# A change to a kernel

A Trainium2 kernel in raw Bass. Each change is traced through the code before it is run; then its result is given, and at the end why.

## The inputs

From the reference program:

~~~python
D_MODEL = 1024
BATCH = 1
SEQ = 2048
DEPTH = 1
DEC_BATCH = 8
DEC_SEQ = 1
PAST_LEN = 16384
PAGE_SIZE = 128
ML_HEADS = 4
ML_DK = D_MODEL // 8
ML_DV = D_MODEL // 8
ML_WIDTH = ML_HEADS * ML_DV
ML_QK_WIDTH = ML_HEADS * ML_DK
ML_CHUNK = 128
CM_HEADS = 4
CM_HEAD_DIM = D_MODEL // 8
CM_WIDTH = CM_HEADS * CM_HEAD_DIM
CM_CHUNK = 128
MIX_WIDTH = ML_WIDTH + CM_WIDTH
IN_SIZES = (ML_QK_WIDTH, ML_QK_WIDTH, ML_WIDTH, ML_WIDTH, ML_HEADS, ML_HEADS, CM_WIDTH, CM_WIDTH)
N_IN = sum(IN_SIZES)
D_FF = -(-8 * D_MODEL // (3 * 256)) * 256
N_MOD = 6
EPS = 1e-6
kernel_name = "hybrid_mlstm_chunkmlp_decode_step"
_drawn_inputs = setup_inputs
def setup_inputs(seed: int = 0) -> dict:
    key = jax.random.key(seed)
    ks = jax.random.split(key, 24)
    f = jnp.float32
    nrm = lambda k_, s: jax.random.normal(k_, s, f)
    inp = {}
    inp['x_prompt'] = nrm(ks[0], (BATCH, SEQ, D_MODEL))
    inp['x_sample'] = nrm(ks[1], (DEC_BATCH, DEC_SEQ, D_MODEL))
    inp['c_prompt'] = nrm(ks[2], (BATCH, D_MODEL))
    inp['c_sample'] = nrm(ks[3], (DEC_BATCH, D_MODEL))
    inp['state_mlstm_C'] = 0.5 * nrm(ks[4], (DEPTH, DEC_BATCH, ML_HEADS, ML_DV, ML_DK))
    inp['state_mlstm_n'] = 0.5 * nrm(ks[5], (DEPTH, DEC_BATCH, ML_HEADS, ML_DK))
    inp['state_mlstm_m'] = nrm(ks[6], (DEPTH, DEC_BATCH, ML_HEADS))
    inp['w_ada'] = nrm(ks[7], (DEPTH, D_MODEL, N_MOD * D_MODEL)) * D_MODEL ** -0.5
    inp['b_ada'] = 0.02 * nrm(ks[8], (DEPTH, N_MOD * D_MODEL))
    inp['g_norm1'] = 1.0 + 0.05 * nrm(ks[9], (DEPTH, D_MODEL))
    inp['w_in'] = nrm(ks[10], (DEPTH, D_MODEL, N_IN)) * D_MODEL ** -0.5
    f_bias = jnp.broadcast_to(jnp.linspace(3.0, 6.0, ML_HEADS, dtype=f), (DEPTH, ML_HEADS))
    i_bias = 0.1 * nrm(ks[11], (DEPTH, ML_HEADS))
    inp['b_gate'] = jnp.concatenate([i_bias, f_bias + 0.05 * nrm(ks[12], (DEPTH, ML_HEADS))], axis=-1)
    inp['g_mlstm_head'] = 1.0 + 0.05 * nrm(ks[13], (DEPTH, ML_HEADS, ML_DV))
    inp['ln_v_g'] = 1.0 + 0.05 * nrm(ks[14], (DEPTH, CM_HEADS, CM_HEAD_DIM))
    inp['ln_v_b'] = 0.02 * nrm(ks[15], (DEPTH, CM_HEADS, CM_HEAD_DIM))
    inp['w_s'] = nrm(ks[16], (DEPTH, CM_HEADS, CM_CHUNK, CM_CHUNK)) * CM_CHUNK ** -0.5
    inp['b_s'] = 1.0 + 0.1 * nrm(ks[17], (DEPTH, CM_HEADS, CM_CHUNK))
    inp['w_out'] = nrm(ks[18], (DEPTH, MIX_WIDTH, D_MODEL)) * MIX_WIDTH ** -0.5
    inp['g_norm2'] = 1.0 + 0.05 * nrm(ks[19], (DEPTH, D_MODEL))
    inp['w_gate_up'] = nrm(ks[20], (DEPTH, D_MODEL, 2 * D_FF)) * D_MODEL ** -0.5
    inp['w_down'] = nrm(ks[21], (DEPTH, D_FF, D_MODEL)) * D_FF ** -0.5
    inp['g_final'] = 1.0 + 0.05 * nrm(ks[22], (D_MODEL,))
    return inp
def setup_inputs(seed=0):
    import zlib
    import numpy as np
    out = dict(_drawn_inputs(seed))
    spreads = {}
    factors = {'g_mlstm_head': 4.37, 'ln_v_b': 2.856}
    for name, (base, spread) in spreads.items():
        noise = np.random.default_rng([zlib.crc32(name.encode()), seed]).standard_normal(out[name].shape)
        drawn = base * np.exp(spread * noise) if base else spread * noise
        out[name] = __import__('jax').numpy.asarray(drawn.astype(out[name].dtype))
    for name, factor in factors.items():
        out[name] = (out[name] * factor).astype(out[name].dtype)
    return out
~~~

## The kernel

This version passes the check below. Parts that the changes do not touch are left out, as marked.

~~~python
from contextlib import ExitStack
import concourse.bass as bass
from concourse import mybir
F32 = mybir.dt.float32
F32R = mybir.dt.float32r
BF16 = mybir.dt.bfloat16
ALU = mybir.AluOpType
ACT = mybir.ActivationFunctionType
AX = mybir.AxisListType
P = 128
D = 1024
KT = D // P
SEQ = 2048
BLK = 512
NBLK = SEQ // BLK
TT = BLK // P
H = 4
HW = H * P
NB = 8
# ... lines 20 to 22 left out
FT = DFF // P
N_IN = 6 * HW + 2 * H
Q0, K0, V0, O0, GATE0 = 0, HW, 2 * HW, 3 * HW, 4 * HW
U0 = GATE0 + 2 * H
S0 = U0 + HW
EPS = 1e-6
QSCALE = float(P) ** -0.5
MASKED = -1.0e30
IN_COLS = [c0 + P * i for c0 in (V0, K0, Q0, S0, O0, U0) for i in range(H)]
N_WIN = len(IN_COLS)
# ... lines 33 to 37 left out
ND = len(DOWN_K)
NSLAB = S_DOWN + ND * KT
# ... lines 40 to 45 stand in the diff
    def __init__(self, sem, per=0, before=0):
        self.sem, self.per, self.before = sem, per, before
    def at(self, blk, n):
        return blk * self.per + (self.before + n)
def hybrid_step(nc, x_prompt, x_sample, c_prompt, c_sample, state_C, state_n, state_m, w_ada, b_ada,
# ... lines 51 to 54 left out
    with ctx:
        base = 16512
        def place(name, shape, dt, at):
            return nc.alloc_sbuf_tensor_at(name, shape, dt, offset=base + at)
# ... lines 59 to 68 left out
        act_hi, U = new("act_hi", [P, FT, BLK], F32R)
        act_lo, _ = new("act_lo", [P, FT, BLK], F32R)
        x_sb, X = new("x_sb", [P, TT, D], F32)
        x1, X1 = new("x1", [P, TT, D], F32)
        work, WK = new("work", [P, 4, BLK], F32)
        raw, _ = new("raw", [P, 2, KT, P], F32)
        w_hi, WH = new("w_hi", [P, 2, KT, P], F32R)
        w_lo, WL = new("w_lo", [P, 2, KT, P], F32R)
        kb = 1024
# ... lines 78 to 96 left out
        CT, _ = new("CT", [P, H, P], F32)
        NT, _ = new("NT", [P, H], F32)
        modS, _ = new("modS", [P, 4, KT, NB], F32)
        xsT, _ = new("xsT", [P, KT, NB], F32)
        s_mix, _ = new("s_mix", [P, 2 * H, 2, NB], F32R)
# ... lines 102 to 109 left out
        ident, _ = new("ident", [P, P], F32)
# ... lines 111 to 113 left out
        prmT, _ = new("prmT", [P, NPR], F32)
# ... lines 115 to 118 left out
        onerow, _ = new("onerow", [P, P], F32)
# ... lines 120 to 127 left out
        WD, _ = new("WD", [P, TT, H], F32)
        dd, _ = new("dd", [P, 4, H], F32)
        SS, _ = new("SS", [P, TT, H], F32)
# ... lines 131 to 133 left out
        MV, _ = new("MV", [P, TT, H, 2], F32)
# ... lines 135 to 153 left out
        s_y = beside("s_y", [D])
        assert s_off[0] <= TT * D * 4
        stage = place("stage", [P, 4, KT * 512], F32, U)
# ... lines 157 to 187 stand in the diff
        T = bank[2:4]
        SP_, EP_, N1, N2 = bank[4:8]
        VST_BANK = [T[0], T[1], N1, N2]
        ML_BANK = [T[0], T[1], SP_, EP_]
# ... lines 192 to 194 left out
        def sem(name):
            if name not in sems:
                sems[name] = ctx.enter_context(nc.semaphore(name))
            return sems[name]
        def signal(name, per, before=0):
# ... lines 200 to 236 left out
        a_done = signal("a_done", TT)
# ... lines 238 to 261 left out
        def each_head(ap, n=P):
            return ap.unsqueeze(2).broadcast_to([ap.shape[0], ap.shape[1], n])
# ... lines 264 to 322 left out
        def _(pool):
# ... lines 324 to 345 left out
            def power(done, out, src, width, rows):
                pool.tensor_tensor(out, src, half[0:rows, 0:width], ALU.pow).then_inc(done, 1)
# ... lines 348 to 351 left out
            def root(blk, n):
                pool.wait_ge(ms.sem, ms.at(blk, n + 1))
                power(rs.sem, rrt[:, :], msq[:, :], TT, P)
            pool.wait_ge(sem("half_set"), 1)
# ... lines 356 to 366 stand in the diff
                        pool.wait_ge(col_done.sem, col_done.at(blk, 1))
                    else:
# ... lines 369 to 373 left out
                for src_done, src, root_done, roots, x, done in (
# ... lines 375 to 377 left out
                    power(root_done.sem, by_row(roots), by_row(src), TT * H, P)
                    pool.wait_ge(root_done.sem, root_done.at(blk, 1))
                    v = x[:, :, :, :].rearrange("p c h e -> p (c h) e")
                    pool.tensor_tensor(v, v, each_head(by_row(roots)), ALU.mult).then_inc(done.sem, 1)
# ... lines 382 to 384 left out
                if not last:
# ... lines 386 to 389 left out
                    pool.sem_inc(x_next.sem, 1)
# ... lines 391 to 398 left out
                if not last:
                    pool.sem_inc(x1_free.sem, 1)
            def sample_root(n):
# ... lines 402 to 407 stand in the diff
            pool.dma_start(m_prompt[0].rearrange("o h -> h o"), mst[0:H, 0:1]).then_inc(sem("fin_out"), 16)
            pool.wait_ge(sem("fin_set"), 1)
# ... lines 410 to 414 left out
        def _(act):
            def fetch(name, dst, src, single=False):
                act.dma_start(dst, src, allow_slow_non_contiguous=single).then_inc(sem(name), 16)
# ... lines 418 to 458 left out
            def sample_squares(done):
                act.activation(tmp[0:NB, :], xs[0:NB, :], ACT.Square, accum_out=sm["sums"][:, :])\
                    .then_inc(done, 1)
            act.wait_ge(sem("xs_in"), 16)
# ... lines 463 to 496 stand in the diff
                    act.wait_ge(slab_used.sem, slab_used.at(blk, s - 1) + j)
                act.activation(w_hi[:, s % 2], raw[:, s % 2], ACT.Copy).then_inc(hi_done.sem, 1)
            def norm_tile(blk, n, k, a_col, b_col):
                act.wait_ge(trx.sem, trx.at(blk, n * KT + k + 1))
                act.wait_ge(h_ready.sem, h_ready.at(blk, n * KT + k - 1))
                act.activation(work[:, 2 + k % 2], NT_BANK[k % 4][:, :], ACT.Identity,
                               scale=a_col[:, k:k + 1], bias=b_col[:, k:k + 1]).then_inc(h32.sem, 1)
            def mix_slab(blk, s):
                h = s % H
                dst, f, scale = [(vT, ACT.Copy, 1.0), (kT, ACT.Copy, 1.0), (qT, ACT.Copy, QSCALE),
# ... lines 507 to 509 left out
                act.activation(dst[:, h, :], G[s % 2][:, :], f, scale=scale).then_inc(evac.sem, 1)
            def gate_log(blk):
                act.wait_ge(row_n.sem, row_n.at(blk, 1))
                act.activation(rows[0:H, 3, :], rows[0:H, 2, :], ACT.Exp).then_inc(row_e.sem, 1)
                act.wait_ge(row_e.sem, row_e.at(blk, 1))
                act.activation(rows[0:H, 4, :], rows[0:H, 3, :], ACT.Ln, bias=1.0).then_inc(row_l.sem, 1)
            def gate_weights(blk):
                act.wait_ge(row_m.sem, row_m.at(blk, 1))
                for c in range(TT):
                    t = slice(c * P, (c + 1) * P)
                    act.activation(RT[32:32 + H, t], rows[0:H, 6, t], ACT.Exp, scale=-1.0,
                                   bias=mst[0:H, c:c + 1])
                    act.activation(RT[96:96 + H, t], RT[0:H, t], ACT.Exp,
                                   bias=R1[0:H, (c + 1) * P - 1:(c + 1) * P])
                act.activation(RT[64:64 + H, :], rows[0:H, 7, :], ACT.Exp, scale=-1.0)\
                    .then_inc(rt_ready.sem, 1)
            def chunk_a(blk, c):
# ... lines 527 to 529 left out
                act.activation(k_tm[:, :, :], T[0][:, :], ACT.Copy).then_inc(ktm_done.sem, 1)
# ... lines 531 to 533 left out
                for h in range(H):
# ... lines 535 to 546 stand in the diff
                            .then_inc(gv_done.sem, 1)
                    elif step == "SO":
                        act.wait_ge(evac.sem, evac.at(blk, 5 * H))
                        act.activation(sigT[:, :, :], sigT[:, :, :], ACT.Sigmoid).then_inc(so_done.sem, 1)
# ... lines 551 to 554 left out
                    elif step[:-1] == "V":
                        c = int(step[1])
                        act.wait_ge(vtr.sem, vtr.at(blk, c + 1))
                        act.activation(v_tm[:, c], T[c % 2][:, :], ACT.Copy).then_inc(vtm_done.sem, 1)
# ... lines 559 to 613 left out
            def out_gate(blk, i, u, done, step, first, gates, g0):
                act.wait_ge(slab_used.sem, slab_used.at(blk, done) + i * step)
                act.wait_ge(ztr.sem, ztr.at(blk, first + u - 1) + i * 2)
                act.activation(work[:, u % 2], G[u % 2][:, :], ACT.Copy,
                               scale=gates[:, bass.ds(i * 2 + (g0 + u), 1)]).then_inc(evac.sem, 1)
            split_hi(0, 0, used=False)
# ... lines 620 to 627 stand in the diff
            fetch("ys_out", y_sample.rearrange("b s d -> (b s) d"), s_y[0:NB, :])
            act.wait_ge(sem("ys_out"), 16)
        @block.vector
        def _(ve):
# ... lines 632 to 634 left out
            def link(ins):
                at["n"] += 1
                ins.then_inc(chain.sem, 1)
                if at["blk"] is None:
                    ve.wait_ge(chain.sem, at["n"])
                else:
                    ve.wait_ge(chain.sem, chain.at(at["blk"], at["n"]))
            def round_off(n):
                while at["n"] < n:
                    k = min(n - at["n"], 100)
                    ve.sem_inc(chain.sem, k)
# ... lines 646 to 651 left out
            ve.memset(onerow[:, :], 1.0).then_inc(sem("ones"), 1)
# ... lines 653 to 657 left out
            ve.tensor_copy(sel8[:, :, :], each_head(ident[0:NB, 0:NB])).then_inc(sem("sel8_set"), 1)
# ... lines 659 to 703 left out
            def sample_norm(sums, mean, root, gain):
                ve.wait_ge(sem(sums), 1)
                ve.tensor_scalar(sm["mean2"][:, :], sm["sums"][:, :], 1.0 / D, EPS, ALU.mult, ALU.add)\
                    .then_inc(sem(mean), 1)
# ... lines 708 to 724 left out
            for j, (c, n) in enumerate(thin_in_cols):
                ve.wait_ge(thin_used.sem, thin_used.at(0, TH_IN + j + 1))
                link(ve.tensor_copy(proj[:, c:c + n], G[(TH_IN + j) % 2][0:NB, 0:n]))
                ve.sem_inc(thin_ev.sem, 1)
            q8, k8, v8 = (proj[:, c:c + HW] for c in (Q0, K0, V0))
            by_head = lambda a: a.rearrange("b (h e) -> b h e", h=H)
# ... lines 731 to 832 stand in the diff
                                 ALU.subtract).then_inc(lo_done.sem, 1)
            def split_vector(dst_hi, dst_lo, src):
                link(ve.tensor_copy(dst_hi, src))
                return ve.tensor_tensor(dst_lo, src, dst_hi.bitcast(F32), ALU.subtract)
# ... lines 837 to 851 left out
            def gate_scans(blk):
# ... lines 853 to 862 left out
                for c in range(TT):
                    t = slice(c * P, (c + 1) * P)
                    last = (c + 1) * P - 1
# ... lines 866 to 884 left out
            def chunk_b(blk, c):
                wi = col[:, c, 32:32 + H]
                em = col[:, c, 64:64 + H]
# ... lines 888 to 909 left out
            def vs_stats(blk):
# ... lines 911 to 920 left out
                mean = MV[:, :, :, 0].rearrange("p c h -> p (c h)")
# ... lines 922 to 1001 left out
            def sample_up():
                halves(SP_, FT, s_g[:, :, :])
                halves(EP_, FT, s_u[:, :, :])
                ve.sem_inc(sem("s_up"), 1)
# ... lines 1006 to 1017 stand in the diff
                        chunk_a(blk, int(step[1]))
                    elif step[0] == "B":
                        chunk_b(blk, int(step[1]))
                    elif step[:-1] == "CU":
# ... lines 1022 to 1030 left out
                with ve.Fori(0, FT) as i:
                    split_lo(blk, S_UP + 1, j=i * 2)
                    ve.wait_ge(evac.sem, evac.at(blk, N_WIN + N_OUT + 1) + i)
# ... lines 1034 to 1056 left out
                if last:
                    sample_scaled(2, s_x2[:, :, :])
                    ve.tensor_tensor(s_h32[:, :, :], s_t[:, :, :], each_head(prmT[:, PR_GF:PR_GF + KT], NB),
# ... lines 1060 to 1066 stand in the diff
            ve.tensor_copy(work[:, 0], T[0][:, :])
            ve.tensor_copy(work[0:H, 1, 0:P], T[1][0:H, 0:P]).then_inc(sem("fin_set"), 1)
# ... lines 1069 to 1073 left out
        def _(pe):
            mm = pe.matmul
            pe.sem_inc(thin_used.sem, 4)
# ... lines 1077 to 1089 left out
            pe.sem_inc(thin_ev.sem, 2)
# ... lines 1091 to 1124 left out
            pe.wait_ge(sem("h1T_set"), 1)
            for j, (c, n) in enumerate(thin_in_cols):
# ... lines 1127 to 1159 stand in the diff
                for n, (k, r) in enumerate(tiles):
                    if before_tile is not None:
                        before_tile(k)
                    last = n == len(tiles) - 1
# ... lines 1164 to 1191 left out
            def gates(blk):
                pe.wait_ge(h32.sem, h32.at(blk, 0))
                for k in range(KT):
                    w = slice(36 * k, 36 * k + P)
                    pe.wait_ge(h_ready.sem, h_ready.at(blk, k + 1 - KT))
                    mm(EP_[:, :], gw_lo[:, w], hT_hi[:, k, :], start=k == 0, stop=False)
                    mm(EP_[:, :], gw_hi[:, w], hT_lo[:, k, :], start=False, stop=False)
                    ins = mm(EP_[:, :], gw_hi[:, w], hT_hi[:, k, :], start=False, stop=k == KT - 1)
                ins.then_inc(gates_ps.sem, 1)
            def columns(blk):
                pe.wait_ge(rt_ready.sem, rt_ready.at(blk, 1))
                for c in range(TT):
                    ins = pe.transpose(SP_[:, c * P:(c + 1) * P], RT[:, c * P:(c + 1) * P], ident[:, :])
                ins.then_inc(col_ps.sem, 1)
            def decays(blk):
# ... lines 1207 to 1309 left out
            pe.sem_inc(zadd.sem, 2)
            pe.sem_inc(h_ready.sem, 2)
            pe.sem_inc(evac.sem, 1)
            pe.sem_inc(gated.sem, 1)
            pe.sem_inc(silu_done.sem, 1)
            pe.sem_inc(ct_done.sem, 1)
# ... lines 1316 to 1326 stand in the diff
                        v_tokens(blk, int(step[1]))
                    elif step[0] == "A":
                        chunk_a(blk, int(step[1]))
                    elif step[0] == "B":
# ... lines 1331 to 1350 left out
                with pe.Fori(0, FT // 2) as half_i:
                    for pair in range(2):
                        slabs, n = half_i * 4, half_i * 2
                        slab_ready(blk, S_UP + 2 * pair, slabs)
                        pe.wait_ge(evac.sem, evac.at(blk, N_WIN + N_OUT + pair) + n)
# ... lines 1356 to 1368 left out
                def down_gemm(n, u, i):
                    pe.wait_ge(evac.sem, evac.at(blk, N_WIN + N_OUT + FT + n - 1) + i * 2)
                    for q, (k0, k1) in enumerate(DOWN_K):
# ... lines 1372 to 1379 left out
                        if last:
                            if n == 0 and q == 0:
                                pe.wait_ge(sem("s_act_set"), 1)
                            ins = sample_product(s_columns(N2, n, i * 2), q % 2, s_act, tiles,
                                                 start=q == 0, stop=q == ND - 1)
                        ins.then_inc(slab_used.sem, 1)
                output(blk, KT, N_WIN + N_OUT + FT, down_gemm,
# ... lines 1387 to 1393 stand in the diff
            for h in range(H):
                pe.transpose(T[0][:, h * P:(h + 1) * P], CT[:, h, :], ident[:, :])
            pe.transpose(T[1][0:H, 0:P], NT[:, :], ident[:, :]).then_inc(sem("fin_ps"), 1)
# ... lines 1397 to 1423 left out
~~~

## The check

Each version is built for the chip and then run in the instruction-level simulator with its race detector on. The run must end, and the outputs must be finite and agree with the reference within bounds. A version can fail by a data race, a semaphore race, a deadlock, NaN or inf, wrong values, a read of memory that it has not written, or a refusal by the build. The simulator fills memory that was never written with NaN and refuses most reads of bytes that still belong to an earlier tile.

## Change 1, to the kernel above

~~~diff
--- before.py
+++ after.py
@@ -40,6 +40,8 @@
 PRE = [0, 1, 2, 3, "R1", 4, "V0", "R2", 5, "V1", "R3", 6, "V2", 7, "R4", "V3", 8, 9, "COL", 10, "WD", 11]
 MIX = ["A0", 12, "B0", 13, "A1", 14, "B1", 15, "GV", "A2", 16, "B2", 17, "VST", 18, "A3", 19, "SO", "B3",
        20, "CMS", "CU0", 21, "CU1", "ML", 22, "CU2", 23, "CU3"]
+FIRST = {0: ("SG",), 1: ("SW", "SB"), 2: ("SC",), 3: ("SV",), 4: ("SH", "C0"), 5: ("C1", "C2"), 6: ("C3",),
+         7: ("C4", "C5"), 8: ("C6",), 9: ("C7",), 10: ("SN",), 11: ("SX",)}
 PR_G1, PR_G2, PR_HEAD, PR_LNG, PR_GF = 0, 8, 16, 20, 24
 NPR = 32
 class Signal:
@@ -157,31 +159,31 @@
         proj = place("proj", [NB, N_IN], F32, U + 64 * kb)
         mod = place("mod", [R, NMOD * D], F32, HT)
         hTs = place("hTs", [P, KT, R], F32, HT + 24 * kb)
-        mixTs = place("mixTs", [P, 2 * H, NB], F32, WL + 7 * kb)
+        mixTs = place("mixTs", [P, 2 * H, NB], F32, X1 + 15 * kb + 768)
         prm = place("prm", [NPR, P], F32, HT + 27 * kb)
         C0 = place("C0", [P, NB, H, P], F32, U + 48 * kb)
         hrow = place("hrow", [NB, D], F32, X1)
-        g1b = place("g1b", [NB, D], F32, X1 + 4 * kb)
-        sel8 = place("sel8", [NB, NB, P], F32, X1 + 8 * kb)
-        lnrow = place("lnrow", [NB, 2, HW], F32, X1 + 12 * kb)
+        g1b = place("g1b", [NB, D], F32, WL)
+        sel8 = place("sel8", [NB, NB, P], F32, X1 + 4 * kb)
+        lnrow = place("lnrow", [NB, 2, HW], F32, U + 77 * kb)
         xs = place("xs", [R, D], F32, WK)
-        tmp = place("tmp", [P, D], F32, WK + 4 * kb)
+        tmp = place("tmp", [P, D], F32, U + 84 * kb)
         w_raw = place("w_raw", [P, H, P], F32, WH)
         gw_raw = place("gw_raw", [P, KT * 36 + 92], F32, WH + 2 * kb)
         lnb_lh = place("lnb_lh", [2, H, P], F32, WH + 4 * kb)
         cmb_rh = place("cmb_rh", [2, H, P], F32, WH + 6 * kb)
-        n0 = place("n0", [NB, H, P], F32, WL)
-        bcx = place("bcx", [NB, 4, H, NB], F32, WL + 2 * kb)
-        colq = place("colq", [P, 16, H, NB], F32, WL + 3 * kb)
+        n0 = place("n0", [NB, H, P], F32, X1 + 8 * kb)
+        bcx = place("bcx", [NB, 4, H, NB], F32, X1 + 14 * kb)
+        colq = place("colq", [P, 16, H, NB], F32, U + 81 * kb)
         sm = {}
-        sm_at = [WL + 5 * kb]
+        sm_at = [X1 + 14 * kb + 512]
         for n, w in (("g", 8), ("bg", 8), ("nA", 4), ("e", 4), ("l", 4), ("lf", 4), ("mi", 4), ("m", 4),
                      ("m0", 4), ("em", 4), ("qk", 4), ("nq", 4), ("den", 4), ("den2", 4), ("quant", 16),
                      ("sums", 1), ("mean2", 1), ("r", 1), ("w00", 4), ("bs0", 4), ("mean", 4), ("var", 4),
                      ("rv", 4)):
             sm[n] = place("sm_" + n, [NB, w], F32, sm_at[0])
             sm_at[0] += 32 if w <= 8 else 64
-        assert sm_at[0] <= WL + 7 * kb
+        assert sm_at[0] <= X1 + 15 * kb + 768
         assert base + top[0] <= 229344, top[0]
         bank = [ctx.enter_context(nc.psum_tensor(f"bank{i}", [P, 512], F32)) for i in range(8)]
         G = bank[0:2]
@@ -356,11 +358,6 @@
             root(0, -1)
             pool.wait_ge(sem("ms1s"), 1)
             power(sem("r1s"), sm["r"][:, :], sm["mean2"][:, :], 1, NB)
-            pool.wait_ge(sem("vars"), 1)
-            power(sem("rvs"), sm["rv"][:, :], sm["var"][:, :], H, NB)
-            pool.wait_ge(sem("msml"), 1)
-            power(sem("rmls"), colq[:, 9].rearrange("p h b -> p (h b)"),
-                  colq[:, 8].rearrange("p h b -> p (h b)"), H * NB, P)
             def pool_block(blk, last):
                 for c in range(TT):
                     if c == 0:
@@ -402,6 +399,11 @@
                 pool.wait_ge(sem("s_mean"), n)
                 power(sem("s_root"), s_r[:, :], s_ms[:, :], NB, P)
             pool.sem_inc(x1_free.sem, 1)
+            pool.wait_ge(sem("vars"), 1)
+            power(sem("rvs"), sm["rv"][:, :], sm["var"][:, :], H, NB)
+            pool.wait_ge(sem("msml"), 1)
+            power(sem("rmls"), colq[:, 9].rearrange("p h b -> p (h b)"),
+                  colq[:, 8].rearrange("p h b -> p (h b)"), H * NB, P)
             with pool.Fori(0, NBLK - 1) as blk:
                 pool_block(blk, False)
             pool_block(NBLK - 1, True)
@@ -463,34 +465,42 @@
             sample_squares(sem("ss1s"))
             act.wait_ge(thin_used.sem, thin_used.at(0, N_ADA + 4))
             fetch("C_in", C0[:, :, :, :], state_C[0].rearrange("b h e d -> e b h d"))
-            act.wait_ge(sem("nAs"), 1)
-            act.activation(sm["e"][:, :], sm["nA"][:, :], ACT.Exp).then_inc(sem("es"), 1)
-            act.wait_ge(sem("es"), 1)
-            act.activation(sm["l"][:, :], sm["e"][:, :], ACT.Ln, bias=1.0).then_inc(sem("ls"), 1)
-            act.wait_ge(sem("wargs"), 1)
-            act.activation(sm["quant"][:, 4:12], sm["quant"][:, 4:12], ACT.Exp).then_inc(sem("wexp"), 1)
-            act.activation(sm["em"][:, :], sm["m"][:, :], ACT.Exp, scale=-1.0).then_inc(sem("wexp"), 1)
-            fetch("small_out", m_sample[0], sm["m"][:, :])
-            act.activation(proj[:, U0:U0 + 2 * HW], proj[:, U0:U0 + 2 * HW], ACT.Gelu_apprx_tanh)\
-                .then_inc(sem("gelus"), 1)
-            act.wait_ge(sem("oTs"), 1)
-            act.activation(colq[:, 10], colq[:, 1], ACT.Sigmoid).then_inc(sem("sigs"), 1)
-            act.wait_ge(sem("n_new"), 1)
-            fetch("small_out", n_sample[0], n0[:, :, :])
-            act.wait_ge(sem("wv_set"), 1)
-            for b in range(NB):
-                act.wait_ge(sem("qkb"), b + 1)
-                if b > 0:
-                    act.wait_ge(sem("C_upd"), b)
-                for h in range(H):
-                    ins = act.activation(tmp[:, HW + h * P:HW + (h + 1) * P],
-                                         bank[4 + b % 2][:, h * P:(h + 1) * P], ACT.Copy,
-                                         scale=colq[:, 3, h, b:b + 1])
-                ins.then_inc(sem("vk_set"), 1)
-            act.wait_ge(sem("C_upd"), NB)
-            fetch("thin_out", C_sample[0].rearrange("b h e d -> e b h d"), C0[:, :, :, :])
-            act.wait_ge(sem("vs_new"), 1)
-            fetch("thin_out", vs_sample[0].rearrange("b s h e -> (b s) (h e)"), proj[:, S0:S0 + HW])
+            def for_samples(step):
+                if step == "SG":
+                    act.wait_ge(sem("nAs"), 1)
+                    act.activation(sm["e"][:, :], sm["nA"][:, :], ACT.Exp).then_inc(sem("es"), 1)
+                    act.wait_ge(sem("es"), 1)
+                    act.activation(sm["l"][:, :], sm["e"][:, :], ACT.Ln, bias=1.0).then_inc(sem("ls"), 1)
+                elif step == "SW":
+                    act.wait_ge(sem("wargs"), 1)
+                    act.activation(sm["quant"][:, 4:12], sm["quant"][:, 4:12], ACT.Exp)\
+                        .then_inc(sem("wexp"), 1)
+                    act.activation(sm["em"][:, :], sm["m"][:, :], ACT.Exp, scale=-1.0)\
+                        .then_inc(sem("wexp"), 1)
+                    fetch("small_out", m_sample[0], sm["m"][:, :])
+                elif step == "SB":
+                    act.activation(proj[:, U0:U0 + 2 * HW], proj[:, U0:U0 + 2 * HW], ACT.Gelu_apprx_tanh)\
+                        .then_inc(sem("gelus"), 1)
+                elif step == "SC":
+                    act.wait_ge(sem("oTs"), 1)
+                    act.activation(colq[:, 10], colq[:, 1], ACT.Sigmoid).then_inc(sem("sigs"), 1)
+                    act.wait_ge(sem("n_new"), 1)
+                    fetch("small_out", n_sample[0], n0[:, :, :])
+                elif step == "SN":
+                    act.wait_ge(sem("vs_new"), 1)
+                    fetch("thin_out", vs_sample[0].rearrange("b s h e -> (b s) (h e)"), proj[:, S0:S0 + HW])
+                    act.wait_ge(sem("C_upd"), NB)
+                    fetch("thin_out", C_sample[0].rearrange("b h e d -> e b h d"), C0[:, :, :, :])
+                elif step[0] == "C":
+                    b = int(step[1])
+                    act.wait_ge(sem("wv_set"), 1)
+                    act.wait_ge(sem("qkb"), b + 1)
+                    if b > 0:
+                        act.wait_ge(sem("C_upd"), b)
+                    for h in range(H):
+                        ins = act.activation(tmp[:, HW + h * P:HW + (h + 1) * P], N2[:, h * P:(h + 1) * P],
+                                             ACT.Copy, scale=colq[:, 3, h, b:b + 1])
+                    ins.then_inc(sem("vk_set"), 1)
             def split_hi(blk, s, used=True, j=0):
                 act.wait_ge(raw_in[s % 2].sem, raw_in[s % 2].at(blk, 16 * (s // 2 + 1)) + j * 8)
                 if used:
@@ -535,12 +545,16 @@
                     ins = act.activation(E_sb[:, h, :], EP_[:, h * P:(h + 1) * P], ACT.Exp,
                                          bias=col[:, c, h:h + 1])
                 ins.then_inc(e_done.sem, 1)
-            def act_block(blk, last):
+            def act_block(blk, last, first=False):
                 for step in PRE + MIX:
                     if isinstance(step, int):
+                        if first and step == N_WIN // 2:
+                            act.wait_ge(sem("thin_out"), 32)
                         mix_slab(blk, step)
                         if step + 2 <= N_WIN:
                             split_hi(blk, step + 2)
+                        for piece in FIRST.get(step, ()) if first else ():
+                            for_samples(piece)
                     elif step == "GV":
                         act.wait_ge(evac.sem, evac.at(blk, 4 * H))
                         act.activation(vsT[:, :, :], vsT[:, :, :], ACT.Gelu_apprx_tanh)\
@@ -620,8 +634,8 @@
             for k in range(KT):
                 norm_tile(0, -1, k, A1, modT[:, 0:KT])
             split_hi(0, 1, used=False)
-            act.wait_ge(sem("thin_out"), 32)
-            with act.Fori(0, NBLK - 1) as blk:
+            act_block(0, False, first=True)
+            with act.Fori(1, NBLK - 1) as blk:
                 act_block(blk, False)
             act_block(NBLK - 1, True)
             act.wait_ge(sem("s_done"), 1)
@@ -731,102 +745,112 @@
             wi8, wg8, s8, rd8 = (sm["quant"][:, 4 * i:4 * i + 4] for i in (1, 2, 0, 3))
             g = sm["g"]
             ve.sem_inc(sem("proj_set"), 1)
-            link(ve.tensor_tensor(g[:, :], proj[:, GATE0:GATE0 + 2 * H], sm["bg"][:, :], ALU.add))
-            ve.scalar_tensor_tensor(out=sm["nA"][:, :], in0=g[:, H:2 * H], scalar=-1.0, in1=g[:, H:2 * H],
-                                    op0=ALU.mult, op1=ALU.min).then_inc(sem("nAs"), 1)
-            ve.wait_ge(sem("ls"), 1)
-            link(ve.scalar_tensor_tensor(out=sm["lf"][:, :], in0=g[:, H:2 * H], scalar=0.0,
-                                         in1=sm["l"][:, :], op0=ALU.min, op1=ALU.subtract))
-            link(ve.tensor_tensor(sm["mi"][:, :], sm["lf"][:, :], sm["m0"][:, :], ALU.add))
-            link(ve.tensor_tensor(sm["m"][:, :], sm["mi"][:, :], g[:, 0:H], ALU.max))
-            ve.tensor_tensor(wi8, sm["mi"][:, :], sm["m"][:, :], ALU.subtract)
-            ve.tensor_tensor(wg8, g[:, 0:H], sm["m"][:, :], ALU.subtract).then_inc(sem("wargs"), 1)
-            link(ve.tensor_tensor(tmp[0:NB, 0:HW], q8, k8, ALU.mult))
-            ve.tensor_reduce(sm["qk"][:, :], by_head(tmp[0:NB, 0:HW]), AX.X, ALU.add)
-            link(ve.tensor_tensor(tmp[0:NB, HW:2 * HW], n0[:, :, :].rearrange("b h e -> b (h e)"), q8,
-                                  ALU.mult))
-            link(ve.tensor_reduce(sm["nq"][:, :], by_head(tmp[0:NB, HW:2 * HW]), AX.X, ALU.add))
-            ve.wait_ge(sem("wexp"), 2)
-            ve.scalar_tensor_tensor(out=s8, in0=sm["qk"][:, :], scalar=QSCALE, in1=wg8, op0=ALU.mult,
-                                    op1=ALU.mult)
-            link(ve.scalar_tensor_tensor(out=sm["den"][:, :], in0=sm["nq"][:, :], scalar=QSCALE, in1=wi8,
-                                         op0=ALU.mult, op1=ALU.mult))
-            link(ve.tensor_tensor(sm["den2"][:, :], sm["den"][:, :], s8, ALU.add))
-            link(ve.scalar_tensor_tensor(out=sm["den"][:, :], in0=sm["den2"][:, :], scalar=-1.0,
-                                         in1=sm["den2"][:, :], op0=ALU.mult, op1=ALU.max))
-            link(ve.tensor_tensor(sm["den2"][:, :], sm["den"][:, :], sm["em"][:, :], ALU.max))
-            link(ve.reciprocal(rd8, sm["den2"][:, :]))
-            ve.tensor_tensor(n0[:, :, :], n0[:, :, :], each_head(wi8), ALU.mult)
-            link(ve.tensor_tensor(by_head(tmp[0:NB, 0:HW]), by_head(k8), each_head(wg8), ALU.mult))
-            ve.tensor_tensor(n0[:, :, :], n0[:, :, :], by_head(tmp[0:NB, 0:HW]), ALU.add)\
-                .then_inc(sem("n_new"), 1)
-            for i in range(4):
-                ins = ve.tensor_tensor(bcx[:, i, :, :],
-                                       ident[0:NB, 0:NB].unsqueeze(1).broadcast_to([NB, H, NB]),
-                                       sm["quant"][:, 4 * i:4 * i + 4].unsqueeze(2)
-                                       .broadcast_to([NB, H, NB]), ALU.mult)
-            ins.then_inc(sem("bcx_set"), 1)
-            ve.wait_ge(sem("bc_ps"), 1)
-            ve.tensor_copy(colq[:, 12:16, :, :].rearrange("p a h b -> p (a h b)"), EP_[:, 0:4 * H * NB])
-            ve.wait_ge(sem("vo_ps"), 1)
-            ve.tensor_copy(colq[:, 0:2, :, :].rearrange("p a h b -> p (a h b)"), N2[:, 0:2 * H * NB])\
-                .then_inc(sem("oTs"), 1)
-            ve.wait_ge(sem("oTs"), 1)
             sT, wiT, wgT, rdT = (colq[:, 12 + i] for i in range(4))
-            ve.tensor_tensor(colq[:, 3], colq[:, 0], wgT, ALU.mult).then_inc(sem("wv_set"), 1)
             vs8, u8 = proj[:, S0:S0 + HW], proj[:, U0:U0 + HW]
             ta, tb = hrow[:, 0:HW], hrow[:, HW:2 * HW]
-            ve.wait_ge(sem("gelus"), 1)
-            link(ve.tensor_reduce(sm["mean"][:, :], by_head(vs8), AX.X, ALU.add))
-            link(ve.tensor_scalar(sm["den"][:, :], sm["mean"][:, :], 1.0 / P, None, ALU.mult))
-            link(ve.tensor_tensor(by_head(vs8), by_head(vs8), each_head(sm["den"][:, :]), ALU.subtract))
-            link(ve.tensor_tensor(ta, vs8, vs8, ALU.mult))
-            link(ve.tensor_reduce(sm["mean"][:, :], by_head(ta), AX.X, ALU.add))
-            ve.tensor_scalar(sm["var"][:, :], sm["mean"][:, :], 1.0 / P, EPS, ALU.mult, ALU.add)\
-                .then_inc(sem("vars"), 1)
-            ve.wait_ge(sem("rvs"), 1)
-            link(ve.tensor_tensor(by_head(vs8), by_head(vs8), each_head(sm["rv"][:, :]), ALU.mult))
-            link(ve.tensor_tensor(vs8, vs8, lnrow[:, 0, :], ALU.mult))
-            link(ve.tensor_tensor(vs8, vs8, lnrow[:, 1, :], ALU.add))
-            ve.sem_inc(sem("vs_new"), 1)
-            link(ve.tensor_tensor(by_head(ta), by_head(vs8), each_head(sm["w00"][:, :]), ALU.mult))
-            link(ve.tensor_tensor(by_head(tb), by_head(ta), each_head(sm["bs0"][:, :]), ALU.add))
-            ve.tensor_tensor(ta, tb, u8, ALU.mult).then_inc(sem("hcm"), 1)
-            ve.wait_ge(sem("C_in"), 16)
-            for b in range(NB):
-                ve.wait_ge(sem("qkb"), b + 1)
-                Qb = T[b % 2][:, :].rearrange("p (h d) -> p h d", h=H)
-                t0 = tmp[:, 0:HW].rearrange("p (h d) -> p h d", h=H)
-                t1 = tmp[:, HW:2 * HW].rearrange("p (h d) -> p h d", h=H)
-                link(ve.tensor_tensor(t0, C0[:, b], Qb, ALU.mult))
-                ve.tensor_reduce(colq[:, 2, :, b], t0, AX.X, ALU.add)
-                link(ve.tensor_tensor(C0[:, b], C0[:, b], each_head(wiT[:, :, b]), ALU.mult))
-                ve.wait_ge(sem("vk_set"), b + 1)
-                ve.tensor_tensor(C0[:, b], C0[:, b], t1, ALU.add).then_inc(sem("C_upd"), 1)
-            ve.wait_ge(sem("C_upd"), NB)
-            ve.tensor_tensor(colq[:, 4], colq[:, 0], sT, ALU.mult)
-            link(ve.scalar_tensor_tensor(out=colq[:, 5], in0=colq[:, 2], scalar=QSCALE, in1=wiT,
-                                         op0=ALU.mult, op1=ALU.mult))
-            link(ve.tensor_tensor(colq[:, 6], colq[:, 4], colq[:, 5], ALU.add))
-            link(ve.tensor_tensor(colq[:, 11], colq[:, 6], rdT, ALU.mult))
-            ve.tensor_tensor(colq[:, 7], colq[:, 11], colq[:, 11], ALU.mult).then_inc(sem("sqml"), 1)
-            ve.wait_ge(sem("ssml_ps"), 1)
-            ve.tensor_scalar(colq[:, 8].rearrange("p h b -> p (h b)"), N1[:, 0:H * NB], 1.0 / P, EPS,
-                             ALU.mult, ALU.add).then_inc(sem("msml"), 1)
-            ve.wait_ge(sem("rmls"), 1)
-            ve.wait_ge(sem("sigs"), 1)
-            link(ve.tensor_tensor(colq[:, 6], colq[:, 11], colq[:, 9], ALU.mult))
-            for h in range(H):
-                ve.scalar_tensor_tensor(out=mixTs[:, h, :], in0=colq[:, 6, h, :],
-                                        scalar=prmT[:, PR_HEAD + h:PR_HEAD + h + 1],
-                                        in1=colq[:, 10, h, :], op0=ALU.mult, op1=ALU.mult)
-            ve.wait_ge(sem("hcm_ps"), 1)
-            link(ve.tensor_copy(mixTs[:, H:2 * H, :].rearrange("p h b -> p (h b)"), N2[:, 64:64 + H * NB]))
-            link(ve.tensor_copy(s_mix[:, :, 0, :], mixTs[:, :, :]))
-            ve.tensor_tensor(s_mix[:, :, 1, :], mixTs[:, :, :], s_mix[:, :, 0, :].bitcast(F32), ALU.subtract)\
-                .then_inc(sem("s_mix_set"), 1)
-            ve.wait_ge(sem("s_mix_set"), 1)
-            ve.wait_ge(sem("small_out"), 32)
+            def for_samples(step):
+                if step == "SG":
+                    link(ve.tensor_tensor(g[:, :], proj[:, GATE0:GATE0 + 2 * H], sm["bg"][:, :], ALU.add))
+                    ve.scalar_tensor_tensor(out=sm["nA"][:, :], in0=g[:, H:2 * H], scalar=-1.0, in1=g[:, H:2 * H],
+                                            op0=ALU.mult, op1=ALU.min).then_inc(sem("nAs"), 1)
+                elif step == "SW":
+                    ve.wait_ge(sem("ls"), 1)
+                    link(ve.scalar_tensor_tensor(out=sm["lf"][:, :], in0=g[:, H:2 * H], scalar=0.0,
+                                                 in1=sm["l"][:, :], op0=ALU.min, op1=ALU.subtract))
+                    link(ve.tensor_tensor(sm["mi"][:, :], sm["lf"][:, :], sm["m0"][:, :], ALU.add))
+                    link(ve.tensor_tensor(sm["m"][:, :], sm["mi"][:, :], g[:, 0:H], ALU.max))
+                    ve.tensor_tensor(wi8, sm["mi"][:, :], sm["m"][:, :], ALU.subtract)
+                    ve.tensor_tensor(wg8, g[:, 0:H], sm["m"][:, :], ALU.subtract).then_inc(sem("wargs"), 1)
+                    link(ve.tensor_tensor(tmp[0:NB, 0:HW], q8, k8, ALU.mult))
+                    ve.tensor_reduce(sm["qk"][:, :], by_head(tmp[0:NB, 0:HW]), AX.X, ALU.add)
+                    link(ve.tensor_tensor(tmp[0:NB, HW:2 * HW], n0[:, :, :].rearrange("b h e -> b (h e)"), q8,
+                                          ALU.mult))
+                    link(ve.tensor_reduce(sm["nq"][:, :], by_head(tmp[0:NB, HW:2 * HW]), AX.X, ALU.add))
+                    ve.wait_ge(sem("wexp"), 2)
+                    ve.scalar_tensor_tensor(out=s8, in0=sm["qk"][:, :], scalar=QSCALE, in1=wg8, op0=ALU.mult,
+                                            op1=ALU.mult)
+                    link(ve.scalar_tensor_tensor(out=sm["den"][:, :], in0=sm["nq"][:, :], scalar=QSCALE, in1=wi8,
+                                                 op0=ALU.mult, op1=ALU.mult))
+                    link(ve.tensor_tensor(sm["den2"][:, :], sm["den"][:, :], s8, ALU.add))
+                    link(ve.scalar_tensor_tensor(out=sm["den"][:, :], in0=sm["den2"][:, :], scalar=-1.0,
+                                                 in1=sm["den2"][:, :], op0=ALU.mult, op1=ALU.max))
+                    link(ve.tensor_tensor(sm["den2"][:, :], sm["den"][:, :], sm["em"][:, :], ALU.max))
+                    link(ve.reciprocal(rd8, sm["den2"][:, :]))
+                    ve.tensor_tensor(n0[:, :, :], n0[:, :, :], each_head(wi8), ALU.mult)
+                    link(ve.tensor_tensor(by_head(tmp[0:NB, 0:HW]), by_head(k8), each_head(wg8), ALU.mult))
+                    ve.tensor_tensor(n0[:, :, :], n0[:, :, :], by_head(tmp[0:NB, 0:HW]), ALU.add)\
+                        .then_inc(sem("n_new"), 1)
+                elif step == "SB":
+                    for i in range(4):
+                        ins = ve.tensor_tensor(bcx[:, i, :, :],
+                                               ident[0:NB, 0:NB].unsqueeze(1).broadcast_to([NB, H, NB]),
+                                               sm["quant"][:, 4 * i:4 * i + 4].unsqueeze(2)
+                                               .broadcast_to([NB, H, NB]), ALU.mult)
+                    ins.then_inc(sem("bcx_set"), 1)
+                elif step == "SC":
+                    ve.wait_ge(sem("bc_ps"), 1)
+                    ve.tensor_copy(colq[:, 12:16, :, :].rearrange("p a h b -> p (a h b)"), SP_[:, 128:128 + 4 * H * NB])
+                    ve.wait_ge(sem("vo_ps"), 1)
+                    ve.tensor_copy(colq[:, 0:2, :, :].rearrange("p a h b -> p (a h b)"), SP_[:, 0:2 * H * NB])\
+                        .then_inc(sem("oTs"), 1)
+                    ve.wait_ge(sem("oTs"), 1)
+                    ve.tensor_tensor(colq[:, 3], colq[:, 0], wgT, ALU.mult).then_inc(sem("wv_set"), 1)
+                elif step == "SV":
+                    ve.wait_ge(sem("gelus"), 1)
+                    link(ve.tensor_reduce(sm["mean"][:, :], by_head(vs8), AX.X, ALU.add))
+                    link(ve.tensor_scalar(sm["den"][:, :], sm["mean"][:, :], 1.0 / P, None, ALU.mult))
+                    link(ve.tensor_tensor(by_head(vs8), by_head(vs8), each_head(sm["den"][:, :]), ALU.subtract))
+                    link(ve.tensor_tensor(ta, vs8, vs8, ALU.mult))
+                    link(ve.tensor_reduce(sm["mean"][:, :], by_head(ta), AX.X, ALU.add))
+                    ve.tensor_scalar(sm["var"][:, :], sm["mean"][:, :], 1.0 / P, EPS, ALU.mult, ALU.add)\
+                        .then_inc(sem("vars"), 1)
+                elif step == "SH":
+                    ve.wait_ge(sem("rvs"), 1)
+                    link(ve.tensor_tensor(by_head(vs8), by_head(vs8), each_head(sm["rv"][:, :]), ALU.mult))
+                    link(ve.tensor_tensor(vs8, vs8, lnrow[:, 0, :], ALU.mult))
+                    link(ve.tensor_tensor(vs8, vs8, lnrow[:, 1, :], ALU.add))
+                    ve.sem_inc(sem("vs_new"), 1)
+                    link(ve.tensor_tensor(by_head(ta), by_head(vs8), each_head(sm["w00"][:, :]), ALU.mult))
+                    link(ve.tensor_tensor(by_head(tb), by_head(ta), each_head(sm["bs0"][:, :]), ALU.add))
+                    ve.tensor_tensor(ta, tb, u8, ALU.mult).then_inc(sem("hcm"), 1)
+                elif step == "SN":
+                    ve.wait_ge(sem("C_upd"), NB)
+                    ve.tensor_tensor(colq[:, 4], colq[:, 0], sT, ALU.mult)
+                    link(ve.scalar_tensor_tensor(out=colq[:, 5], in0=colq[:, 2], scalar=QSCALE, in1=wiT,
+                                                 op0=ALU.mult, op1=ALU.mult))
+                    link(ve.tensor_tensor(colq[:, 6], colq[:, 4], colq[:, 5], ALU.add))
+                    link(ve.tensor_tensor(colq[:, 11], colq[:, 6], rdT, ALU.mult))
+                    ve.tensor_tensor(colq[:, 7], colq[:, 11], colq[:, 11], ALU.mult).then_inc(sem("sqml"), 1)
+                    ve.wait_ge(sem("ssml_ps"), 1)
+                    ve.tensor_scalar(colq[:, 8].rearrange("p h b -> p (h b)"), N1[:, 0:H * NB], 1.0 / P, EPS,
+                                     ALU.mult, ALU.add).then_inc(sem("msml"), 1)
+                elif step == "SX":
+                    ve.wait_ge(sem("rmls"), 1)
+                    ve.wait_ge(sem("sigs"), 1)
+                    link(ve.tensor_tensor(colq[:, 6], colq[:, 11], colq[:, 9], ALU.mult))
+                    for h in range(H):
+                        ve.scalar_tensor_tensor(out=mixTs[:, h, :], in0=colq[:, 6, h, :],
+                                                scalar=prmT[:, PR_HEAD + h:PR_HEAD + h + 1],
+                                                in1=colq[:, 10, h, :], op0=ALU.mult, op1=ALU.mult)
+                    ve.wait_ge(sem("hcm_ps"), 1)
+                    link(ve.tensor_copy(mixTs[:, H:2 * H, :].rearrange("p h b -> p (h b)"), SP_[:, 64:64 + H * NB]))
+                    link(ve.tensor_copy(s_mix[:, :, 0, :], mixTs[:, :, :]))
+                    ve.tensor_tensor(s_mix[:, :, 1, :], mixTs[:, :, :], s_mix[:, :, 0, :].bitcast(F32), ALU.subtract)\
+                        .then_inc(sem("s_mix_set"), 1)
+                elif step[0] == "C":
+                    ve.wait_ge(sem("C_in"), 16)
+                    b = int(step[1])
+                    ve.wait_ge(sem("qkb"), b + 1)
+                    Qb = N1[:, :].rearrange("p (h d) -> p h d", h=H)
+                    t0 = tmp[:, 0:HW].rearrange("p (h d) -> p h d", h=H)
+                    t1 = tmp[:, HW:2 * HW].rearrange("p (h d) -> p h d", h=H)
+                    link(ve.tensor_tensor(t0, C0[:, b], Qb, ALU.mult))
+                    ve.tensor_reduce(colq[:, 2, :, b], t0, AX.X, ALU.add)
+                    link(ve.tensor_tensor(C0[:, b], C0[:, b], each_head(wiT[:, :, b]), ALU.mult))
+                    ve.wait_ge(sem("vk_set"), b + 1)
+                    ve.tensor_tensor(C0[:, b], C0[:, b], t1, ALU.add).then_inc(sem("C_upd"), 1)
+                    if b == NB - 1:
+                        ve.wait_ge(sem("small_out"), 32)
             def split_lo(blk, s, j=0):
                 ve.wait_ge(hi_done.sem, hi_done.at(blk, s + 1) + j)
                 ve.tensor_tensor(w_lo[:, s % 2], raw[:, s % 2], w_hi[:, s % 2].bitcast(F32),
@@ -1006,12 +1030,14 @@
                 ve.wait_ge(sem("s_silu"), 1)
                 link(ve.tensor_tensor(s_a[:, :, :], s_g[:, :, :], s_u[:, :, :], ALU.mult))
                 split_vector(s_act[:, :, 0, :], s_act[:, :, 1, :], s_a[:, :, :]).then_inc(sem("s_act_set"), 1)
-            def ve_block(blk, last):
+            def ve_block(blk, last, first=False):
                 at["blk"], at["n"] = blk, 0
                 for step in PRE + MIX:
                     if isinstance(step, int):
                         if step + 2 <= N_WIN:
                             split_lo(blk, step + 2)
+                        for piece in FIRST.get(step, ()) if first else ():
+                            for_samples(piece)
                     elif step in handlers:
                         handlers[step](blk)
                     elif step[0] == "A":
@@ -1060,7 +1086,8 @@
                                      ALU.mult).then_inc(sem("s_y_set"), 1)
                 else:
                     round_off(BLK_CHAIN)
-            with ve.Fori(0, NBLK - 1) as blk:
+            ve_block(0, False, first=True)
+            with ve.Fori(1, NBLK - 1) as blk:
                 ve_block(blk, False)
             ve_block(NBLK - 1, True)
             ve.wait_ge(sem("fin_ps"), 1)
@@ -1127,33 +1154,39 @@
                 t = TH_IN + j
                 pe.wait_ge(thin_ev.sem, thin_ev.at(0, t - 1))
                 thin(t, G[t % 2][0:NB, 0:n], hTs[:, :, 0:NB], 0, KT, n)
-            pe.wait_ge(sem("proj_set"), 1)
-            for i, c0 in enumerate((V0, O0)):
-                for h in range(H):
-                    ins = pe.transpose(N2[:, (i * H + h) * NB:(i * H + h + 1) * NB],
-                                       proj[:, c0 + h * P:c0 + (h + 1) * P], ident[0:NB, 0:NB])
-            ins.then_inc(sem("vo_ps"), 1)
-            pe.wait_ge(sem("bcx_set"), 1)
-            mm(EP_[:, 0:4 * H * NB], onerow[0:NB, :], bcx[:, :, :, :].rearrange("p a h b -> p (a h b)"),
-               start=True, stop=True).then_inc(sem("bc_ps"), 1)
-            pe.wait_ge(sem("oTs"), 1)
-            pe.wait_ge(sem("sel8_set"), 1)
-            for b in range(NB):
-                if b >= 2:
-                    pe.wait_ge(sem("C_upd"), b - 1)
-                mm(T[b % 2][:, :], sel8[:, b, :], proj[:, Q0:Q0 + HW], start=True, stop=True)
-                mm(bank[4 + b % 2][:, :], sel8[:, b, :], proj[:, K0:K0 + HW], start=True, stop=True)\
-                    .then_inc(sem("qkb"), 1)
-                if b == 1:
+            def for_samples(step):
+                if step == "SG":
+                    pe.wait_ge(sem("proj_set"), 1)
+                    for i, c0 in enumerate((V0, O0)):
+                        for h in range(H):
+                            ins = pe.transpose(SP_[:, (i * H + h) * NB:(i * H + h + 1) * NB],
+                                               proj[:, c0 + h * P:c0 + (h + 1) * P], ident[0:NB, 0:NB])
+                    ins.then_inc(sem("vo_ps"), 1)
+                elif step == "SB":
+                    pe.wait_ge(sem("bcx_set"), 1)
+                    mm(SP_[:, 128:128 + 4 * H * NB], onerow[0:NB, :],
+                       bcx[:, :, :, :].rearrange("p a h b -> p (a h b)"), start=True, stop=True)\
+                        .then_inc(sem("bc_ps"), 1)
+                elif step == "SH":
+                    pe.wait_ge(sem("oTs"), 1)
                     pe.wait_ge(sem("hcm"), 1)
                     for h in range(H):
-                        ins = pe.transpose(N2[:, 64 + h * NB:64 + (h + 1) * NB], hrow[:, h * P:(h + 1) * P],
+                        ins = pe.transpose(SP_[:, 64 + h * NB:64 + (h + 1) * NB], hrow[:, h * P:(h + 1) * P],
                                            ident[0:NB, 0:NB])
                     ins.then_inc(sem("hcm_ps"), 1)
-            pe.wait_ge(sem("sqml"), 1)
-            mm(N1[:, 0:H * NB], onerow[:, :], colq[:, 7].rearrange("p h b -> p (h b)"), start=True,
-               stop=True).then_inc(sem("ssml_ps"), 1)
-            pe.wait_ge(sem("s_mix_set"), 1)
+                elif step == "SN":
+                    pe.wait_ge(sem("sqml"), 1)
+                    mm(N1[:, 0:H * NB], onerow[:, :], colq[:, 7].rearrange("p h b -> p (h b)"), start=True,
+                       stop=True).then_inc(sem("ssml_ps"), 1)
+                elif step[0] == "C":
+                    b = int(step[1])
+                    if b == 0:
+                        pe.wait_ge(sem("sel8_set"), 1)
+                    else:
+                        pe.wait_ge(sem("C_upd"), b)
+                    mm(N1[:, :], sel8[:, b, :], proj[:, Q0:Q0 + HW], start=True, stop=True)
+                    mm(N2[:, :], sel8[:, b, :], proj[:, K0:K0 + HW], start=True, stop=True)\
+                        .then_inc(sem("qkb"), 1)
             pe.sem_inc(slab_used.sem, 1)
             pe.sem_inc(ztr.sem, 2)
             def product(out, slot, rhs_hi, rhs_lo, tiles, start=True, stop=True, before_tile=None):
@@ -1316,11 +1349,15 @@
             handlers = {"R1": gates, "COL": columns, "WD": decays, "VST": vs_tokens, "CMS": spatial,
                         "ML": finish_heads}
             norm_out(0, -1, x_sb, range(KT))
-            def pe_block(blk, last):
+            def pe_block(blk, last, first=False):
+                if last:
+                    pe.wait_ge(sem("s_mix_set"), 1)
                 gates(blk)
                 for step in PRE + MIX:
                     if isinstance(step, int):
                         mix_slab(blk, step)
+                        for piece in FIRST.get(step, ()) if first else ():
+                            for_samples(piece)
                     elif step in ("COL", "WD", "VST", "CMS", "ML"):
                         handlers[step](blk)
                     elif step[0] == "V":
@@ -1387,7 +1424,8 @@
                        None if last else lambda ks: norm_out(blk, 1, x_sb, ks))
                 if last:
                     sample_sum()
-            with pe.Fori(0, NBLK - 1) as blk:
+            pe_block(0, False, first=True)
+            with pe.Fori(1, NBLK - 1) as blk:
                 pe_block(blk, False)
             pe_block(NBLK - 1, True)
             pe.wait_ge(zadd.sem, zadd.at(NBLK - 1, 2 * KT))
~~~

### Trace

1. The hunks, in order:
- `FIRST` attaches sample pieces to slabs 0 to 11.
- Placements: `mixTs`, `sel8`, `n0`, `bcx`, `sm` move into X1; `g1b` to WL; `lnrow`, `colq`, `tmp` to U+77, 81 and 84 kb.
- Pool: the `rvs` and `rmls` powers move after `x1_free`.
- ACT: sample work becomes `for_samples`; the `thin_out` wait moves to slab 12; block 0 is peeled.
- VE: same split. PSUM sources become SP_ at 0:64, 64:96 and 128:256, and N1.
- PE: same split. Targets are SP_, N1 and N2; the `s_mix_set` wait moves to the last block.

2. Placement in bytes. In X1 (16 KiB): `hrow` 0-4096, `sel8` 4096-8192, `n0` 8192-10240, `bcx` 14336-14848. `sm` has 22 entries of 32 bytes and one of 64, 768 bytes, ending at 15616. `mixTs` starts at 16128 and is 2·4·8·4 = 256 bytes, ending at 16384. No overlap. In U (88 KiB with FT = 22): `C0` 48-64 kb, `proj` 12320 bytes from 64 kb, `lnrow` 77-81, `colq` 81-83, `tmp` 84-88. No overlap among these either. Which block buffers share U is in left-out lines and cannot be settled.

3. Is `g1b` at WL overwritten by `w_lo` too early? `split_lo` is VE's own write, and `sample_norm` takes the gain in VE code placed earlier. The chain wait of `link` on `sample_norm`, which VE passes before any `split_lo`, orders the pair. The exact first `split_lo` call is left out; nothing printed opposes this.

4. Does `tmp` still clash with `work`? `norm_tile` writes `work[:, 2 + k % 2]`, WK+4 kb up to 8 kb. The old `tmp` was there; the new one is in U. `work` no longer aliases a live `tmp`.

5. Deadlock over the first steps. Slab 0: VE posts `nAs`, ACT answers `es` and `ls`. Slab 1: VE SW posts `wargs`, ACT SW posts two `wexp`, VE continues to `n_new`, then SB posts `bcx_set`; PE SB posts `bc_ps`. Slab 2: VE SC needs `bc_ps` and `vo_ps`, both already issued; ACT SC needs `oTs` and `n_new`. Slab 3: ACT's `gelus` came in SB. Slab 4: VE SH needs `rvs`; Pool waits only `vars`, from SV. PE SH waits `hcm`; VE reaches it after `split_lo(6)`, which needs ACT's work after PE slab 4, already done. No cycle.

6. The C pieces. b = 0: PE writes N1 and N2 and raises `qkb` to 1. VE reads N1, ACT reads N2 and posts `vk_set` 1, VE adds and posts `C_upd` 1. b = 1: PE waits `C_upd` ≥ 1, which follows VE's N1 read and ACT's N2 read. b = 7 waits for 7. VE's last piece waits `small_out` 32, from both small DMAs. The single bank pair is safe. `C_upd` reaches 8 before SN.

7. Pool order: `msml` must arrive before `pool_block(0)`. `msml` comes at slab 10, after COL and before WD. The printed Pool block first waits `col_done`, so it would start around there anyway. Whether something before slab 10 needs Pool's block work is left out.

8. `chain`: pieces in block 0 add 1 + 12 + 5 + 5 + 16 + 3 + 3 = 45 links. `round_off(BLK_CHAIN)` only pads upward, so the total must stay within BLK_CHAIN. That constant and the normal link count are left out; open.

9. Lifetime of the SP_ contents. At slab 0 PE writes SP_[:, 0:64], at slab 1 SP_[:, 128:256]. VE SC reads both and posts `oTs`. PE SH waits `oTs` and `hcm`, then transposes `hrow` into `SP_[:, 64 + h * NB:...]`, columns 64 to 96. The reads at SC are closed off by `oTs`.

10. Who reads columns 64:96, and when? Only VE SX: `ve.wait_ge(sem("hcm_ps"), 1)` then `tensor_copy(mixTs[:, H:2 * H, :]..., SP_[:, 64:64 + H * NB])`. FIRST puts SH at slab 4 and SX at slab 11. PRE between them reads `8, 9, "COL", 10, "WD", 11`. PE's `columns` does `pe.transpose(SP_[:, c * P:(c + 1) * P], RT[...], ident)` for c = 0..3, columns 0 to 512. Its c = 0 transpose covers 64:96. Its only printed wait is `rt_ready`, which knows nothing of SX. So SX finds RT's transpose in place of the chunk-MLP head output. The old code kept this in N2 and copied it before block 0, with PE held by `s_mix_set`.

11. Is that COL write ordered with the SX read? VE reaches SX after `split_lo(13)`, which waits `hi_done` for slab 13. ACT issues that after its evacuation of slab 11, which follows PE's COL in PE order. So write precedes read: by itself this gives finite wrong values in the sample mix, not a race.

12. What is the next PE write to SP_? After slab 11 the list gives "A0" at once. The chunk's scores go through SP_ and EP_ (ACT's chunk step reads EP_ into `E_sb`). SX starts only after PE has finished slab 11, with a `split_lo`, the `rmls` and `sigs` waits, a link, four `scalar_tensor_tensor` and then the SP_ copy. PE in that interval is already in A0. What could hold PE back? The old `pe.wait_ge(sem("s_mix_set"), 1)` now stands only under `if last:`, so block 0 does not have it. Slab 12's `w_lo` was made at slab 10, so weights do not hold PE either. `col_done` is met before SX, and Pool's block follows `rmls`, which also precedes the SX read. `hcm_ps` orders only the SH write. PE's waits inside `chunk_a` are left out, but no semaphore posted after the SX read is printed with a waiter in A0.

13. Consequence: VE's read of bank 4 and PE's A0 write to bank 4 appear unordered, close in time, in the same bank and quadrants. The Trainium skill's PSUM page says a TensorE write beside a VectorE read of one bank and quadrant is a collision even at disjoint columns, and that the hardware does not arbitrate.

14. Other banks briefly: `ssml` in N1 at slab 10 is read by VE SN, then PE goes to WD, whose target is left out. If it is N1, the same kind of missing wait appears: nothing printed makes PE wait for `msml`. `gates` uses EP_, which no sample piece now touches.

15. Weighing. The overwritten hcm columns are certain: COL is between SH and SX. The unordered reuse of SP_ by A0 depends partly on hidden chunk lines, but the deleted `s_mix_set` wait was the printed guard, and the simulator's race detector stops there before any output is compared. The forecast is a data race on the SP_ bank, with wrong sample values as the runner-up.

Verdict before the run: it fails with a data race (chance of passing: 4 in 100).

### Result

The version failed with a data race.

~~~text
PsumBankConflict: PSUM bank conflict (core 0): DVE READ(bank4) and the earlier PE WRITE(bank4) both use PSUM bank 4, partitions 0-31, and nothing orders them: the earlier instruction is PE instruction #642 and engine DVE is only synchronized with PE instructions through #629.
Prior Instruction I-5547 :  PE Matmult out=[dt.float32@bank4_set+384:[[512, 128], [1, 128]]] in=[dt.float32@qT_59_set+1536:[[2048, 128], [1, 128]], dt.float32@kT_60_set+1536:[[2048, 128], [1, 128]]] start_tensor_calc=True stop_tensor_calc=True tile_size=(128, 128) tile_position=(0, 0)  update:S[a_done]++1
Current Instruction I-2795 : DVE TensorCopy wait:S[hcm_ps]>=1 out=[dt.float32@mixTs_138_set+32:[[64, 128], [1, 32]]] in=[dt.float32@bank4_set+64:[[512, 128], [1, 32]]]  update:S[ve_chain]++1
  Fil
~~~

## Trying a fix

Steps 10, 12 and 13 found it. The DVE TensorCopy of `bank4+64` into `mixTs` is the SX copy; PE #642, a `qT`/`kT` matmul raising `a_done`, is A0. DVE knows PE only through #629. The copy must end before COL; inside SH, PE's `C_upd` wait orders it. The `mixTs` products then need their own link.

~~~diff
--- before.py
+++ after.py
@@ -814,4 +814,6 @@
                     link(ve.tensor_tensor(by_head(tb), by_head(ta), each_head(sm["bs0"][:, :]), ALU.add))
                     ve.tensor_tensor(ta, tb, u8, ALU.mult).then_inc(sem("hcm"), 1)
+                    ve.wait_ge(sem("hcm_ps"), 1)
+                    ve.tensor_copy(mixTs[:, H:2 * H, :].rearrange("p h b -> p (h b)"), SP_[:, 64:64 + H * NB])
                 elif step == "SN":
                     ve.wait_ge(sem("C_upd"), NB)
@@ -830,9 +832,8 @@
                     link(ve.tensor_tensor(colq[:, 6], colq[:, 11], colq[:, 9], ALU.mult))
                     for h in range(H):
-                        ve.scalar_tensor_tensor(out=mixTs[:, h, :], in0=colq[:, 6, h, :],
-                                                scalar=prmT[:, PR_HEAD + h:PR_HEAD + h + 1],
-                                                in1=colq[:, 10, h, :], op0=ALU.mult, op1=ALU.mult)
-                    ve.wait_ge(sem("hcm_ps"), 1)
-                    link(ve.tensor_copy(mixTs[:, H:2 * H, :].rearrange("p h b -> p (h b)"), SP_[:, 64:64 + H * NB]))
+                        ins = ve.scalar_tensor_tensor(out=mixTs[:, h, :], in0=colq[:, 6, h, :],
+                                                      scalar=prmT[:, PR_HEAD + h:PR_HEAD + h + 1],
+                                                      in1=colq[:, 10, h, :], op0=ALU.mult, op1=ALU.mult)
+                    link(ins)
                     link(ve.tensor_copy(s_mix[:, :, 0, :], mixTs[:, :, :]))
                     ve.tensor_tensor(s_mix[:, :, 1, :], mixTs[:, :, :], s_mix[:, :, 0, :].bitcast(F32), ALU.subtract)\
~~~

SH copies columns 64 to 96 right after `hcm_ps`; PE's SH needs only `oTs` and `hcm`, so no cycle arises. PE cannot pass C1 before `C_upd` 1, which follows the copy, so COL and A0 find bank 4 read. The link count stays at 45, since the copy's link moves to the last product. Unseen remain BLK_CHAIN, the buffers sharing U, and the `ssml` bank after slab 10; any of these may hide a second fault. Chance of passing: 72 in 100.

The patched version passed the check.

The run confirms that the checker now sees order on bank 4 and right values; it was not run on a chip. The patch cures the fault without a new semaphore: C0's links close the copy before `C_upd` 1, which PE's C1 awaits ahead of COL. VE's wait on `hcm_ps` moves from SX to SH at slab 4. VE already waited in that slab, in C0, for `qkb` 1, which PE posts after the `hrow` transposes. BLK_CHAIN and the buffers that share U stay unprinted, but the passing run shows no fault from either.

## Why change 1 failed

The deciding rule is the message's: accesses by two engines to one PSUM bank in the same 32-partition quadrant need an order, whichever columns they touch. The Trainium skill's PSUM page calls such an overlap a hardware error. Before the change the data sat in N2, and the unconditional wait for `s_mix_set` held PE until it was read. A chip would be harmed: COL's overwrite alone gives wrong sample values (not run).

The trace in hindsight. The forecast was right. Step 12 decided it: A0 writes SP_, and no printed wait holds PE until SX has read. It rested on left-out `chunk_a` lines, and the message confirms both the write and the missing order. Step 10's "PRE between them reads `8, 9, "COL", 10, "WD", 11`" is incomplete: after slab 4 the list first has "V0", "R2", 5, "V1", "R3", 6, "V2", 7, "R4", "V3". The conclusion about COL stands, and the earlier copy answers it. Step 1 says that `sel8` moves into X1, but it was already there: it moves from X1 + 8 kb to X1 + 4 kb, and step 2's layout is right. Recounts agree: 768 bytes for `sm`, 256 for `mixTs`, 45 links, and still 45 after the patch. Steps 2, 7, 8 and 14 left doubts on unprinted lines; the patched version keeps those placements, the Pool order and N1's reuse, and the checker accepts them. Step 14's possible second fault is therefore not seen by the checker; on a chip it was not run.

To carry over. When a one-off PSUM result is moved into a bank that the interleaved block also uses, list every write to that bank between the producer and the reader in each engine's step list, and find the semaphore, posted after the read, that the next writer waits on. Do this especially where a blanket wait such as the one on `s_mix_set` was removed or moved later.
